# A change to a kernel

A Trainium2 kernel in Tile. Each change is traced through the code before it is run; then its result is given, and at the end why.

## The inputs

From the reference program:

~~~python
D_MODEL = 1024
BATCH = 1
SEQ = 2048
DEPTH = 2
N_MIXERS = 2
N_A_LAYERS = (DEPTH + 1) // 2
N_B_LAYERS = DEPTH // 2
BRANCH = D_MODEL
CONFORMER_K = 31
SHORT_K = 3
ALPHA = (2.0 * DEPTH) ** 0.25
BETA = (8.0 * DEPTH) ** -0.25
LN_EPS = 1e-5
kernel_name = "hybrid_conformer_shortconv_deepnorm_adaln"
_drawn_inputs = setup_inputs
def setup_inputs(seed: int = 0) -> dict:
    key = jax.random.key(seed)
    ks = jax.random.split(key, 20)
    d, e = D_MODEL, BRANCH
    f32 = jnp.float32
    nrm = lambda k, shape, s: jax.random.normal(k, shape, f32) * s
    return {
        "x": nrm(ks[0], (BATCH, SEQ, d), 1.0),
        "c": nrm(ks[1], (BATCH, d), 1.0),
        "ada_w": nrm(ks[2], (DEPTH, d, 3 * d), 0.5 * d ** -0.5),
        "ada_b": nrm(ks[3], (DEPTH, 3 * d), 0.01),
        "a_w_in": nrm(ks[4], (N_A_LAYERS, d, 3 * e), d ** -0.5),
        "a_b_in": nrm(ks[5], (N_A_LAYERS, 3 * e), 0.01),
        "a_conv_w": nrm(ks[6], (N_A_LAYERS, CONFORMER_K, e), CONFORMER_K ** -0.5),
        "a_conv_b": nrm(ks[7], (N_A_LAYERS, e), 0.01),
        "a_ln_g": 1.0 + nrm(ks[8], (N_A_LAYERS, e), 0.02),
        "a_ln_b": nrm(ks[9], (N_A_LAYERS, e), 0.01),
        "a_w_out": nrm(ks[10], (N_A_LAYERS, e, d), BETA * e ** -0.5),
        "a_b_out": nrm(ks[11], (N_A_LAYERS, d), 0.01),
        "b_w_in": nrm(ks[12], (N_B_LAYERS, d, 4 * e), d ** -0.5),
        "b_conv_w": nrm(ks[13], (N_B_LAYERS, SHORT_K, e), SHORT_K ** -0.5),
        "b_w_out": nrm(ks[14], (N_B_LAYERS, e, d), BETA * e ** -0.5),
        "post_ln_g": 1.0 + nrm(ks[15], (DEPTH, d), 0.02),
        "post_ln_b": nrm(ks[16], (DEPTH, d), 0.01),
    }
def setup_inputs(seed=0):
    import zlib
    import numpy as np
    out = dict(_drawn_inputs(seed))
    spreads = {}
    factors = {'ada_b': 8.0,
     'a_b_in': 8.0,
     'a_conv_b': 8.0,
     'a_ln_g': 8.0,
     'a_ln_b': 8.0,
     'a_b_out': 8.0,
     'post_ln_b': 4.099}
    for name, (base, spread) in spreads.items():
        noise = np.random.default_rng([zlib.crc32(name.encode()), seed]).standard_normal(out[name].shape)
        drawn = base * np.exp(spread * noise) if base else spread * noise
        out[name] = __import__('jax').numpy.asarray(drawn.astype(out[name].dtype))
    for name, factor in factors.items():
        out[name] = (out[name] * factor).astype(out[name].dtype)
    return out
~~~

## The kernel

This version passes the check below.

~~~python
from collections import deque
from contextlib import ExitStack
import concourse.bass as bass
import concourse.tile as tile
from concourse import mybir
from concourse.masks import make_identity
from concourse._compat import with_exitstack
F32 = mybir.dt.float32
F32R = mybir.dt.float32r
AF = mybir.ActivationFunctionType
ALU = mybir.AluOpType
PSUM = bass.MemoryType.PSUM
DRAM = bass.MemoryType.DRAM
P = 128
D = 1024
S = 2048
K = D // P
KH = K // 2
T = 512
NT = T // P
NQ = S // T
KA = 31
KB = 3
HA = KA - 1
DEPTH = 2
ALPHA = (2.0 * DEPTH) ** 0.25
EPS = 1e-5
BOOST = 100000
BUFS = dict(u=56, raw=3, s=2, w=5, ta=8, hin=4, acc=3, tv=1, xk=2, uf=6)
BANKS = dict(mm=4, tp=2, conv=2)
RATE = {0: 4, 1: 4, 2: 6}
LEAD = {0: 3, 1: 3, 2: 3, 3: 3}
@with_exitstack
def hybrid_trunk(ctx, tc, x, c, ada_w, ada_b, a_w_in, a_b_in, a_conv_w, a_conv_b,
                 a_ln_g, a_ln_b, a_w_out, a_b_out, b_w_in, b_conv_w, b_w_out,
                 post_ln_g, post_ln_b, out):
    nc = tc.nc
    pool = lambda name, bufs=1, **kw: ctx.enter_context(tc.tile_pool(name=name, bufs=bufs, **kw))
    const = pool("const")
    dram = pool("dram", space=DRAM)
    sb = pool("sb")
    psum = pool("psum", space=PSUM)
    def st(tag, shape, name, dtype=F32):
        return sb.tile(shape, dtype, tag=tag, bufs=BUFS[tag], name=name)
    def bank(tag, name):
        return psum.tile([P, T], F32, tag=tag, bufs=BANKS[tag], name=name)
    chains = {}
    def load(dst, src, chain="w"):
        with ExitStack() as order:
            for key in {"w", chain}:
                if key in chains:
                    order.enter_context(tc.issue_after(chains[key]))
            chains[chain] = nc.sync.dma_start(dst, src).ins
    def store(dst, src):
        nc.sync.dma_start(dst, src)
    urgent = lambda: tc.high_priority(offset=BOOST)
    ident = const.tile([P, P], F32, name="ident")
    make_identity(nc, ident)
    ones = const.tile([P, P], F32, name="ones")
    nc.vector.memset(ones, 1.0)
    mhalf = const.tile([P, 1], F32, name="mhalf")
    nc.gpsimd.memset(mhalf, -0.5)
    half_col = const.tile([P, 1], F32, name="half_col")
    nc.vector.memset(half_col, 0.5)
    col = {}
    cols = lambda v: v.rearrange("(j p) -> j p", p=P)
    first = [("c", cols(c[0]), K),
             ("ada_b0", cols(ada_b[0]), 3 * K)]
    second = [("ada_b1", cols(ada_b[1]), 3 * K),
              ("b_in", cols(a_b_in[0]), 3 * K),
              ("conv_b", cols(a_conv_b[0]), K),
              ("ln_g", cols(a_ln_g[0]), K),
              ("ln_b", cols(a_ln_b[0]), K),
              ("wb", b_conv_w[0].rearrange("k (j p) -> (k j) p", p=P), KB * K)]
    wa = a_conv_w[0].rearrange("k (j p) -> (k j) p", p=P)
    half = KA * K // 2
    def load_columns(gi, g):
        n = sum(r[2] for r in g)
        rt = st("uf", [P, P], f"rt{gi}")
        o = 0
        for key, ap, m in g:
            load(rt[o:o + m, :], ap)
            o += m
        pt = bank("conv", f"ptc{gi}")
        nc.tensor.transpose(pt[:, :n], rt[:n, :], ident[:n, :n])
        ct = const.tile([P, n], F32, name=f"cols{gi}")
        nc.vector.tensor_copy(ct, pt[:, :n])
        o = 0
        for key, ap, m in g:
            col[key] = ct[:, o:o + m]
            o += m
    load_columns(0, first)
    cond = const.tile([P, K], F32, name="cond")
    nc.scalar.activation(cond, col["c"], AF.Silu)
    def wa_col(k, e):
        i = k * K + e
        return col["wa0"][:, i:i + 1] if i < half else col["wa1"][:, i - half:i - half + 1]
    dt_ = lambda shape, name: dram.tile(shape, F32, name=name)
    h_dram = [dt_([P, HA + S], f"h_dram{e}") for e in range(K)]
    z_dram = dt_([NQ, K, P, T], "z_dram")
    acc_dram = dt_([NQ, K, P, T], "acc_dram")
    cc_dram = dt_([NQ, K, P, T], "cc_dram")
    x1_dram = dt_([S, D], "x1_dram")
    gb_dram = dt_([2, P, T], "gb_dram")
    w_dram = [dt_([2, K, P, 2, T], f"w_dram{l}") for l in range(2)]
    zero = const.tile([P, HA], F32, name="zero")
    nc.gpsimd.memset(zero, 0.0)
    for e in range(K):
        store(h_dram[e][:, :HA], zero)
    def split(src, hi, lo, eng=None):
        nc.scalar.copy(hi, src)
        (eng or nc.gpsimd).tensor_tensor(lo, src, hi.bitcast(F32), op=ALU.subtract)
    def u_tile(src, name, eng=None):
        hi = st("u", [P, T], name + "h", F32R)
        lo = st("u", [P, T], name + "l", F32R)
        split(src, hi, lo, eng)
        return hi, lo
    UN = ("b11", "b21", "t1", "t2", "b22", "t3", "t4")
    def u_half(src, sc, hf, i, su, bu, tag, name):
        q = sc * 2 + hf
        xk = st("xk", [P, NT, 2, P], f"xk{name}{hf}_{i}")
        load(xk, src[q * T:(q + 1) * T, 2 * i * P:(2 * i + 2) * P]
             .rearrange("(t p) (b j) -> p t b j", p=P, b=2), "u")
        fs = []
        for b in range(2):
            k = 2 * i + b
            pt = bank("tp", f"ptx{name}{hf}_{k}")
            for t in range(NT):
                nc.tensor.transpose(pt[:, t * P:(t + 1) * P], xk[:, t, b, :], ident)
            f = st(tag, [P, T], f"uf{name}{hf}_{k}")
            with urgent():
                nc.scalar.activation(f, pt, AF.Identity, scale=su(k), bias=bu(k))
            fs.append(f)
        return fs
    def u_first(U, fs, name):
        with urgent():
            U["b11"].append(u_tile(fs[0], name + "b11"))
            U["b21"].append(u_tile(fs[1], name + "b21"))
    def u_second(U, f0, f1, name):
        (b11, b21), (b12, b22) = f0, f1
        tt = lambda o, a, b: nc.vector.tensor_tensor(o, a, b, op=ALU.subtract)
        with urgent():
            tt(b11, b12, b11)
            U["t1"].append(u_tile(b11, name + "t1", nc.vector))
            U["b22"].append(u_tile(b22, name + "b22"))
            tt(b11, b22, b11)
            U["t2"].append(u_tile(b11, name + "t2", nc.vector))
            tt(b12, b22, b12)
            U["t3"].append(u_tile(b12, name + "t3"))
            tt(b22, b21, b11)
            U["t4"].append(u_tile(b22, name + "t4", nc.vector))
    def u_step(U, src, sc, i, su, bu, name):
        f0 = u_half(src, sc, 0, i, su, bu, "uf", name)
        u_first(U, f0, f"{name}{i}")
        f1 = u_half(src, sc, 1, i, su, bu, "uf", name)
        u_second(U, f0, f1, f"{name}{i}")
    kept = {}
    PARTS = (1, 2, 5, 6, 3, 7, 4)
    class Pair:
        def __init__(self, w, key, c0, c1, sc, U, before, after):
            self.w, self.key, self.c0, self.c1, self.sc = w, key, c0, c1, sc
            self.U, self.before, self.after = U, before, after
            self.name = f"{key[0]}{key[1]}_{sc}"
            self.parts, self.t, self.banks = {}, {}, {}
            self.gen = None
        def part(self, p):
            if self.gen is None:
                self.gen = self.make()
            while p not in self.parts:
                next(self.gen)
            return self.parts[p]
        def make(self):
            if self.key in kept:
                for n, p in enumerate(PARTS):
                    wt = st("w", [P, 2, KH, P], f"w{self.name}_{p}", F32R)
                    load(wt.bitcast(F32), kept[self.key][n])
                    self.parts[p] = wt
                    yield
                return
            keep = kept[self.key] = dt_([7, P, 2, KH, P], f"kept{self.name}")
            raws = []
            for j, c in enumerate((self.c0, self.c1)):
                raw = st("raw", [P, K, P], f"raw{self.name}_{j}")
                load(raw, self.w[:, c:c + P].rearrange("(k p) j -> p k j", p=P))
                raws.append(raw.rearrange("p (i b) j -> p b i j", b=2))
            a11, a12, a21, a22 = raws[0][:, 0], raws[0][:, 1], raws[1][:, 0], raws[1][:, 1]
            s = st("s", [P, KH, P], f"s{self.name}")
            tt = nc.gpsimd.tensor_tensor
            for n, p in enumerate(PARTS):
                src = s
                if p == 1:
                    src = a11
                elif p == 2:
                    src = a12
                elif p == 5:
                    tt(s, a21, a22, op=ALU.add)
                elif p == 6:
                    tt(s, s, a11, op=ALU.subtract)
                elif p == 3:
                    tt(s, a12, s, op=ALU.subtract)
                elif p == 7:
                    tt(a11, a11, a21, op=ALU.subtract)
                    src = a11
                else:
                    src = a22
                wt = st("w", [P, 2, KH, P], f"w{self.name}_{p}", F32R)
                split(src, wt[:, 0], wt[:, 1])
                store(keep[n], wt.bitcast(F32))
                self.parts[p] = wt
                yield
        BANK = {1: "x", 6: "x", 7: "x", 4: "x", 2: "y", 5: "z", 3: "z"}
        BLOCK = {1: "b11", 2: "b21", 3: "b22", 4: "t4", 5: "t1", 6: "t2", 7: "t3"}
        def mm(self, p, i):
            b = self.BANK[p]
            if b not in self.banks:
                self.banks[b] = bank("mm", f"p{b}{self.name}")
            ps, wt = self.banks[b], self.part(p)
            uh, ul = self.U[self.BLOCK[p]][i]
            first = p in (1, 2, 5)
            start, stop = first and i == 0, i == KH - 1
            nc.tensor.matmul(ps, wt[:, 0, i], uh, start=start, stop=False,
                             skip_group_check=not first)
            nc.tensor.matmul(ps, wt[:, 0, i], ul, start=False, stop=False,
                             skip_group_check=not first)
            nc.tensor.matmul(ps, wt[:, 1, i], uh, start=False, stop=stop,
                             skip_group_check=not first)
        def evacuate(self, p):
            t, bk = self.t, self.banks
            scale, bias0, bias1 = self.before
            def snap(key, b, scale, bias):
                t[key] = st("ta", [P, T], f"{key}{self.name}")
                if bias is None:
                    nc.scalar.copy(t[key], bk[b])
                else:
                    nc.scalar.activation(t[key], bk[b], AF.Identity, scale=scale, bias=bias)
            def add(key, b, scale):
                if scale == 1.0:
                    nc.vector.tensor_tensor(t[key], bk[b], t[key], op=ALU.add)
                else:
                    nc.vector.scalar_tensor_tensor(out=t[key], in0=bk[b], scalar=scale, in1=t[key],
                                                   op0=ALU.mult, op1=ALU.add)
            with urgent():
                if p == 1:
                    snap("c11", "x", scale, bias0)
                elif p == 6:
                    snap("c12", "x", scale, bias0)
                elif p == 5:
                    snap("c22", "z", 1.0, bias1)
                elif p == 2:
                    add("c11", "y", scale)
                    self.after(self, "c11")
                elif p == 3:
                    add("c12", "z", scale)
                    self.after(self, "c12")
                elif p == 7:
                    add("c22", "x", 1.0)
                    self.after(self, "c22")
                else:
                    self.after(self, "c21")
    def stream(pairs, done=()):
        n = len(pairs)
        seq = [(0, 1), (0, 2), (0, 5), (0, 6)]
        for p in range(n):
            seq += [(p, 3), (p + 1, 1), (p, 7), (p + 1, 2), (p + 1, 5), (p, 4), (p + 1, 6)]
        for p, product in seq:
            if p < n and (p, product) not in done:
                pair = pairs[p]
                for i in range(KH):
                    pair.mm(product, i)
                pair.evacuate(product)
                yield p, product
    mod0 = const.tile([P, KH, 2, 2], F32, name="mod0")
    su0 = lambda k: mod0[:, k // 2, 1, k % 2:k % 2 + 1]
    bu0 = lambda k: mod0[:, k // 2, 0, k % 2:k % 2 + 1]
    ab0 = const.tile([P, 2, K], F32, name="ab0")
    nc.vector.tensor_copy(ab0[:, 0], col["ada_b0"][:, :K])
    nc.vector.tensor_scalar(ab0[:, 1], col["ada_b0"][:, K:2 * K], 1.0, None, op0=ALU.add)
    def modulation_a(i):
        pm = bank("conv", f"pm{i}")
        for m in range(2):
            raws = []
            for jj in range(4):
                raw = st("u", [P, 2, 2 * P], f"adak{i}_{m}_{jj}")
                load(raw, ada_w[0, jj * 2 * P:(jj + 1) * 2 * P,
                                m * D + 2 * i * P:m * D + (2 * i + 2) * P]
                     .rearrange("(j p) n -> p j n", p=P))
                raws.append(raw)
            for b in range(2):
                o = m * 2 + b
                for j in range(K):
                    nc.tensor.matmul(pm[:, o:o + 1], raws[j // 2][:, j % 2, b * P:(b + 1) * P],
                                     cond[:, j:j + 1], start=(j == 0), stop=(j == K - 1))
        with urgent():
            for m in range(2):
                nc.vector.tensor_tensor(mod0[:, i, m], pm[:, 2 * m:2 * m + 2],
                                        ab0[:, m, 2 * i:2 * i + 2], op=ALU.add)
    sh1 = const.tile([P, K], F32, name="sh1")
    sc1 = const.tile([P, K], F32, name="sc1")
    def ada_sum(l, m, h):
        o = m * D + h * T
        acc = None
        for k in range(K):
            raw = st("uf", [P, T], f"adaw{l}_{m}_{h}_{k}")
            load(raw, ada_w[l, k * P:(k + 1) * P, o:o + T], "back")
            nc.scalar.activation(raw, raw, AF.Identity, scale=cond[:, k:k + 1])
            if acc is None:
                acc = raw
            else:
                nc.gpsimd.tensor_tensor(acc, acc, raw, op=ALU.add)
            if k % 2:
                yield
        return acc
    def modulation_b():
        for m, mod in enumerate((sh1, sc1)):
            for h in range(2):
                acc = yield from ada_sum(1, m, h)
                pm = bank("tp", f"pmb{m}_{h}")
                for j in range(4):
                    nc.tensor.matmul(pm[:, j:j + 1], acc[:, j * P:(j + 1) * P], ones[:, :1],
                                     start=True, stop=True)
                o = m * K + h * 4
                nc.vector.tensor_tensor(mod[:, h * 4:(h + 1) * 4], pm[:, :4],
                                        col["ada_b1"][:, o:o + 4], op=ALU.add)
        nc.vector.tensor_scalar(sc1, sc1, 1.0, None, op0=ALU.add)
    def fold_gate(l, w_out, bias=None):
        for h in range(2):
            sl = slice(h * T, (h + 1) * T)
            acc = yield from ada_sum(l, 2, h)
            grow = st("uf", [P, T], f"grow{l}_{h}")
            load(grow, ada_b[l:l + 1, 2 * D + h * T:2 * D + (h + 1) * T].broadcast_to([P, T]), "back")
            pg = bank("tp", f"pg{l}_{h}")
            nc.tensor.matmul(pg, ones, acc, start=True, stop=True)
            nc.vector.tensor_tensor(grow, pg, grow, op=ALU.add)
            nc.gpsimd.tensor_scalar(grow, grow, 1.0 / ALPHA, None, op0=ALU.mult)
            if bias is not None:
                row = st("uf", [P, T], f"gb{l}_{h}")
                load(row, bias[0:1, sl].broadcast_to([P, T]), "back")
                nc.gpsimd.tensor_tensor(row, row, grow, op=ALU.mult)
                store(gb_dram[h], row)
            for k in range(K):
                w = st("uf", [P, T], f"wf{l}_{h}_{k}")
                load(w, w_out[k * P:(k + 1) * P, sl], "back")
                nc.gpsimd.tensor_tensor(w, w, grow, op=ALU.mult)
                wt = st("raw", [P, 2, T], f"wo{l}_{h}_{k}", F32R)
                split(w, wt[:, 0], wt[:, 1])
                store(w_dram[l][h, k], wt.bitcast(F32))
                yield
    todo = deque()
    ready = {}
    stats = {}
    def conv_a(e, q):
        lead = LEAD[q]
        mid = (KA + lead) // 2
        ts = {}
        def begin():
            h = ts["h"] = st("hin", [P, HA + T], f"h{q}_{e}")
            nc.sync.dma_start(h, h_dram[e][:, q * T:q * T + HA + T])
            ts["a"] = bank("conv", f"pca{q}_{e}")
            ts["b"] = bank("conv", f"pcb{q}_{e}")
            acc = ts["acc"] = st("acc", [P, T], f"acc{q}_{e}")
            nc.scalar.activation(ts["b"], h[:, mid:mid + T], AF.Identity, scale=wa_col(mid, e))
            nc.scalar.activation(acc, h[:, :T], AF.Identity, scale=wa_col(0, e),
                                 bias=col["conv_b"][:, e:e + 1])
            for k in range(1, lead):
                part = st("tv", [P, T], f"part{q}_{e}_{k}")
                nc.scalar.activation(part, h[:, k:k + T], AF.Identity, scale=wa_col(k, e))
                nc.gpsimd.tensor_tensor(acc, acc, part, op=ALU.add)
        def tap(k, src, dst):
            nc.vector.scalar_tensor_tensor(out=ts[dst], in0=ts["h"][:, k:k + T],
                                           scalar=wa_col(k, e), in1=ts[src],
                                           op0=ALU.mult, op1=ALU.add)
        def end():
            acc = ts["acc"]
            nc.vector.tensor_tensor(acc, ts["a"], acc, op=ALU.add)
            store(acc_dram[q, e], acc)
            late.append((e, q, acc))
            if len(late) > 1:
                statistics(*late.popleft())
        todo.append(begin)
        todo.append(lambda: (tap(lead, "acc", "a"), tap(mid + 1, "b", "b")))
        for i in range(1, max(mid - lead, KA - mid - 1)):
            if lead + i < mid:
                todo.append(lambda k=lead + i: tap(k, "a", "a"))
            k = mid + 1 + i
            if k < KA:
                todo.append(lambda k=k: tap(k, "b", "acc" if k == KA - 1 else "b"))
        todo.append(end)
    late = deque()
    emitted = [0] * NQ
    def statistics(e, q, acc):
        emitted[q] += 1
        if q not in stats:
            stats[q] = const.tile([P, NT, K, 6], F32, tag="s6", bufs=2, name=f"s6{q}")
        pt = bank("tp", f"pl{q}_{e}")
        for t in range(NT):
            nc.tensor.transpose(pt[:, t * P:(t + 1) * P], acc[:, t * P:(t + 1) * P], ident)
        with urgent():
            for t in range(NT):
                nc.vector.bn_stats(stats[q][:, t, e, :], pt[:, t * P:(t + 1) * P])
    def conv_steps(n):
        for _ in range(min(n, len(todo))):
            todo.popleft()()
    w_in_a, w_in_b = a_w_in[0], b_w_in[0]
    half_b = const.tile([P, 2, K], F32, name="half_b")
    windows = set()
    def after_ag(e, sc):
        def window(pair, key, hf):
            q = sc * 2 + hf
            store(h_dram[e][:, HA + q * T:HA + (q + 1) * T], pair.t[key])
            windows.add((e, q))
        def after(pair, key):
            t = pair.t
            hb = half_b[:, 1, e:e + 1]
            if key == "c22":
                nc.scalar.activation(t["c22"], t["c22"], AF.Tanh, scale=0.5, bias=hb)
                nc.vector.scalar_tensor_tensor(out=t["c22"], in0=t["c22"], scalar=1.0, in1=t["c12"],
                                               op0=ALU.add, op1=ALU.mult)
                window(pair, "c22", 1)
            elif key == "c21":
                t["c21"] = st("ta", [P, T], f"c21{pair.name}")
                nc.scalar.activation(t["c21"], pair.banks["x"], AF.Tanh, scale=0.5, bias=hb)
                nc.vector.scalar_tensor_tensor(out=t["c21"], in0=t["c21"], scalar=1.0, in1=t["c11"],
                                               op0=ALU.add, op1=ALU.mult)
                window(pair, "c21", 0)
        return after
    def after_zz(e, sc):
        def after(pair, key):
            t = pair.t
            hf = int(key in ("c12", "c22"))
            if key == "c21":
                t["c21"] = st("ta", [P, T], f"c21{pair.name}")
                nc.scalar.activation(t["c21"], pair.banks["x"], AF.Silu,
                                     bias=col["b_in"][:, 2 * K + e + 1:2 * K + e + 2])
            else:
                nc.scalar.activation(t[key], t[key], AF.Silu)
            store(z_dram[sc * 2 + hf, e + int(key in ("c21", "c22"))], t[key])
        return after
    def pairs_a(sc, U):
        bias = lambda m, e: col["b_in"][:, m * K + e:m * K + e + 1]
        res = []
        for e in range(K):
            res.append(Pair(w_in_a, ("a", e), e * P, D + e * P, sc, U,
                            (0.5, half_b[:, 0, e:e + 1], None), after_ag(e, sc)))
            if e % 2:
                f = e - 1
                res.append(Pair(w_in_a, ("z", f), 2 * D + f * P, 2 * D + e * P, sc, U,
                                (1.0, bias(2, f), bias(2, e)), after_zz(f, sc)))
        return res
    def a_norm(q, gs):
        mv = const.tile([P, 2, NT], F32, tag="mvn", bufs=2, name=f"mv{q}")
        sb_ = const.tile([P, 2, NT], F32, tag="sbn", bufs=2, name=f"sb{q}")
        with urgent():
            for t in range(NT):
                nc.vector.bn_aggr(mv[:, :, t], stats[q][:, t])
            nc.gpsimd.tensor_scalar(sb_[:, 1], mv[:, 1], EPS, None, op0=ALU.add)
            nc.gpsimd.tensor_tensor(sb_[:, 0], sb_[:, 1], mhalf.broadcast_to([P, NT]), op=ALU.pow)
            nc.vector.scalar_tensor_tensor(out=sb_[:, 1], in0=mv[:, 0], scalar=-1.0, in1=sb_[:, 0],
                                           op0=ALU.mult, op1=ALU.mult)
        rows = []
        for i in range(2):
            pt = bank("tp", f"pb{q}_{i}")
            with urgent():
                for t in range(NT):
                    nc.tensor.transpose(pt[:, t * P:(t + 1) * P],
                                        sb_[:, i, t:t + 1].broadcast_to([P, P]), ident)
            rows.append(pt)
        yield
        for e in range(K):
            v = st("uf", [P, T], f"v{q}_{e}")
            load(v, acc_dram[q, e], "n")
            zz = st("uf", [P, T], f"zz{q}_{e}")
            load(zz, z_dram[q, e], "n")
            with urgent():
                nc.vector.tensor_tensor(v, rows[0], v, op=ALU.mult)
                nc.vector.tensor_tensor(v, rows[1], v, op=ALU.add)
                nc.scalar.activation(v, v, AF.Silu, scale=col["ln_g"][:, e:e + 1],
                                     bias=col["ln_b"][:, e:e + 1])
                nc.gpsimd.tensor_tensor(v, v, zz, op=ALU.mult)
                gs.append(u_tile(v, f"ga{q}_{e}"))
            if e % 2:
                yield
    def b_gate(q, gs):
        for e in range(K):
            v = st("uf", [P, T], f"vb{q}_{e}")
            load(v, cc_dram[q, e], "n")
            with urgent():
                gs.append(u_tile(v, f"gb{q}_{e}", nc.vector if e % 2 else nc.gpsimd))
    def row_tiles(name, src):
        ts = []
        for h in range(2):
            r = st("u", [P, T], f"{name}_{h}")
            load(r, src(h), "r")
            ts.append(r)
        return ts
    def mixer_out(q, l, gs):
        wide = lambda ap: (lambda h: ap[:, h * T:(h + 1) * T].broadcast_to([P, T]))
        g = row_tiles(f"g{l}_{q}", wide(post_ln_g[l:l + 1, :]))
        b = row_tiles(f"b{l}_{q}", wide(post_ln_b[l:l + 1, :]))
        src, dst = ((x, x1_dram), (x1_dram, out))[l]
        if l == 0:
            gb = row_tiles(f"gb{q}", lambda h: gb_dram[h])
        rts, s6s, late_ = {}, [], deque()
        def residual(t, h):
            rt = rts[t, h] = st("ta", [P, T], f"r{l}_{q}_{t}_{h}")
            load(rt, src[q * T + t * P:q * T + (t + 1) * P, h * T:(h + 1) * T], "r")
            if l == 0:
                nc.gpsimd.tensor_tensor(rt, rt, gb[h], op=ALU.add)
            if h == 0:
                s6s.append(const.tile([P, 2, 6], F32, tag="s6o", bufs=5, name=f"s6{l}_{q}_{t}"))
        def finish(t, rs, mv):
            eng = nc.gpsimd if l == 0 else nc.vector
            nb = const.tile([P, 1], F32, tag="nb", bufs=6, name=f"nb{l}_{q}_{t}")
            nc.vector.scalar_tensor_tensor(out=nb, in0=mv[:, 0:1], scalar=-1.0, in1=rs,
                                           op0=ALU.mult, op1=ALU.mult)
            for h in range(2):
                r = rts[t, h]
                eng = nc.gpsimd if (t + h) % 2 else nc.vector
                nc.scalar.activation(r, r, AF.Identity, scale=rs, bias=nb)
                eng.tensor_tensor(r, r, g[h], op=ALU.mult)
                eng.tensor_tensor(r, r, b[h], op=ALU.add)
                store(dst[q * T + t * P:q * T + (t + 1) * P, h * T:(h + 1) * T], r)
        for t in range(NT):
            residual(t, 0)
        for h in range(2):
            pss = [bank("mm", f"po{l}_{q}_{h}_{t}") for t in range(NT)]
            for k in range(K):
                wt = st("w", [P, 2, T], f"wr{l}_{q}_{h}_{k}", F32R)
                load(wt.bitcast(F32), w_dram[l][h, k])
                gh, gl = gs[k]
                for t in range(NT):
                    sl = slice(t * P, (t + 1) * P)
                    nc.tensor.matmul(pss[t], gh[:, sl], wt[:, 0], start=(k == 0), stop=False)
                    nc.tensor.matmul(pss[t], gh[:, sl], wt[:, 1], start=False, stop=False)
                    nc.tensor.matmul(pss[t], gl[:, sl], wt[:, 0], start=False, stop=(k == K - 1))
                if h == 0 and k >= 4:
                    residual(k - 4, 1)
                yield
            for t in range(NT):
                r = rts[t, h]
                with urgent():
                    nc.vector.tensor_tensor(r, pss[t], r, op=ALU.add)
                    nc.vector.bn_stats(s6s[t][:, h, :], r)
                    if h == 1:
                        mv = const.tile([P, 2], F32, tag="mv", bufs=6, name=f"mv{l}_{q}_{t}")
                        nc.vector.bn_aggr(mv, s6s[t])
                        rs = const.tile([P, 1], F32, tag="rs", bufs=6, name=f"rs{l}_{q}_{t}")
                        nc.gpsimd.tensor_scalar(rs, mv[:, 1:2], EPS / ALPHA ** 2, None, op0=ALU.add)
                        nc.gpsimd.tensor_tensor(rs, rs, mhalf, op=ALU.pow)
                        finish(t, rs, mv)
    halo_b = const.tile([P, K, KB - 1], F32, name="halo_b")
    nc.gpsimd.memset(halo_b, 0.0)
    cc_tiles = {}
    def after_cv(e, sc):
        wbc = lambda k: col["wb"][:, k * K + e:k * K + e + 1]
        def conv(pair, hb, hf):
            nc.gpsimd.tensor_copy(hb[:, :KB - 1], halo_b[:, e, :])
            nc.gpsimd.tensor_copy(halo_b[:, e, :], hb[:, T:])
            cc = cc_tiles[e, sc, hf] = st("ta", [P, T], f"cc{pair.name}_{hf}")
            nc.scalar.activation(cc, hb[:, :T], AF.Identity, scale=wbc(0))
            for k in range(1, KB):
                nc.vector.scalar_tensor_tensor(out=cc, in0=hb[:, k:k + T], scalar=wbc(k),
                                               in1=cc, op0=ALU.mult, op1=ALU.add)
        def after(pair, key):
            t = pair.t
            if key == "c22":
                hb = t["hb1"] = st("hin", [P, HA + T], f"hb1{pair.name}")[:, :KB - 1 + T]
                nc.gpsimd.tensor_tensor(hb[:, KB - 1:], t["c12"], t["c22"], op=ALU.mult)
            elif key == "c21":
                hb = st("hin", [P, HA + T], f"hb0{pair.name}")[:, :KB - 1 + T]
                nc.vector.tensor_tensor(hb[:, KB - 1:], pair.banks["x"], t["c11"], op=ALU.mult)
                conv(pair, hb, 0)
                conv(pair, t["hb1"], 1)
        return after
    def after_zb(e, sc):
        def after(pair, key):
            t = pair.t
            hf = int(key in ("c12", "c22"))
            if key in ("c11", "c12"):
                nc.scalar.activation(t[key], t[key], AF.Silu)
                if key == "c12":
                    for hf in range(2):
                        cc = cc_tiles[e, sc, hf]
                        nc.gpsimd.tensor_tensor(cc, cc, t[f"c1{hf + 1}"], op=ALU.mult)
                return
            cc = cc_tiles[e, sc, hf]
            if key == "c22":
                nc.gpsimd.tensor_tensor(cc, cc, t[key], op=ALU.mult)
            else:
                nc.vector.tensor_tensor(cc, pair.banks["x"], cc, op=ALU.mult)
            store(cc_dram[sc * 2 + hf, e], cc)
        return after
    def pairs_b(sc, U):
        res = []
        for e in range(K):
            res.append(Pair(w_in_b, ("c", e), D + e * P, 2 * D + e * P, sc, U,
                            (1.0, None, None), after_cv(e, sc)))
            res.append(Pair(w_in_b, ("b", e), 3 * D + e * P, e * P, sc, U,
                            (1.0, None, None), after_zb(e, sc)))
        return res
    US = {(l, sc): {n: [] for n in UN} for l in range(2) for sc in range(2)}
    col1 = lambda t: (lambda k: t[:, k:k + 1])
    gs = {(l, q): [] for l in range(2) for q in range(NQ)}
    wanted = deque([(e, q) for e in range(K) for q in (0, 1)] +
                   [(e, q) for q in (2, 3) for e in range(K)])
    def queue_convs():
        while wanted and wanted[0] in windows:
            conv_a(*wanted.popleft())
    for i in range(KH):
        modulation_a(i)
        if i == 0:
            load_columns(1, second)
            nc.vector.tensor_scalar(half_b[:, 0], col["b_in"][:, :K], 0.5, None, op0=ALU.mult)
            nc.vector.tensor_scalar(half_b[:, 1], col["b_in"][:, K:2 * K], 0.5, None, op0=ALU.mult)
            pa = pairs_a(0, US[0, 0]) + pairs_a(1, US[0, 1])
        u_step(US[0, 0], x, 0, i, su0, bu0, "ua0")
        if i == 0:
            for p in (1, 2, 5):
                pa[0].part(p)
        if i == 1:
            load_columns(2, [("wa0", wa[:half], half)])
            load_columns(3, [("wa1", wa[half:], KA * K - half)])
        for p in (1, 2, 5):
            pa[0].mm(p, i)
    done = {(0, 1), (0, 2), (0, 5)}
    for n, p in sorted(done):
        pa[n].evacuate(p)
    def background():
        yield from fold_gate(0, a_w_out[0], a_b_out)
        yield from modulation_b()
        yield from fold_gate(1, b_w_out[0])
    back = background()
    n_a = len(pa) // 2
    for p, product in stream(pa, done):
        sc = int(p >= n_a)
        queue_convs()
        conv_steps(RATE[sc])
        if (p, product) == (n_a - 1, 1):
            for i in range(KH):
                u_step(US[0, 1], x, 1, i, su0, bu0, "ua1")
        if p >= n_a:
            next(back, None)
    for _ in back:
        pass
    queue_convs()
    def steps(gen, rate):
        for _ in gen:
            conv_steps(rate)
    def out_a(q, rate=2):
        steps(a_norm(q, gs[0, q]), rate)
        steps(mixer_out(q, 0, gs[0, q]), rate)
    def out_b(q, rate=2):
        b_gate(q, gs[1, q])
        steps(mixer_out(q, 1, gs[1, q]), rate)
    def need(q):
        while emitted[q] < K:
            if todo:
                conv_steps(1)
            else:
                statistics(*late.popleft())
    def b_first(sc):
        fs = []
        for i in range(KH):
            f = u_half(x1_dram, sc, 0, i, col1(sc1), col1(sh1), "u", f"ub{sc}")
            u_first(US[1, sc], f, f"ub{sc}{i}")
            fs.append(f)
        return fs
    def b_second(sc, fs):
        for i in range(KH):
            f = u_half(x1_dram, sc, 1, i, col1(sc1), col1(sh1), "uf", f"ub{sc}")
            u_second(US[1, sc], fs[i], f, f"ub{sc}{i}")
    def in_b(sc, fs):
        pairs = pairs_b(sc, US[1, sc])
        for p in (1, 2):
            pairs[0].part(p)
        b_second(sc, fs)
        for p, product in stream(pairs):
            conv_steps(RATE[2])
    need(0)
    out_a(0)
    need(1)
    steps(a_norm(1, gs[0, 1]), 2)
    fs = b_first(0)
    steps(mixer_out(1, 0, gs[0, 1]), 2)
    in_b(0, fs)
    out_b(0)
    need(2)
    out_a(2)
    need(3)
    steps(a_norm(3, gs[0, 3]), 2)
    fs = b_first(1)
    steps(mixer_out(3, 0, gs[0, 3]), 2)
    out_b(1)
    in_b(1, fs)
    out_b(2)
    out_b(3)
_INS = ["x", "c", "ada_w", "ada_b", "a_w_in", "a_b_in", "a_conv_w", "a_conv_b", "a_ln_g", "a_ln_b",
        "a_w_out", "a_b_out", "b_w_in", "b_conv_w", "b_w_out", "post_ln_g", "post_ln_b"]
def kernel(**inputs):
    import numpy as _np
    import concourse.bacc as _bacc
    import concourse.tile as _tile
    from concourse import mybir as _mybir
    from concourse.bass_utils import run_bass_kernel_spmd as _run
    nc = _bacc.Bacc("TRN2", target_bir_lowering=False, num_devices=1)
    arrays, args = {}, []
    for name in _INS:
        a = _np.ascontiguousarray(inputs[name])
        if name == "x":
            a = a.reshape(S, D)
        arrays[f"in_{name}_dram"] = a
        args.append(nc.dram_tensor(f"in_{name}_dram", a.shape, _mybir.dt.from_np(a.dtype),
                                   kind="ExternalInput").ap())
    args.append(nc.dram_tensor("out_0_dram", (S, D), F32, kind="ExternalOutput").ap())
    with _tile.TileContext(nc, schedule_with_timeline_sim=True) as tc:
        hybrid_trunk(tc, *args)
    r = _run(nc, [arrays], core_ids=[0])
    return r.results[0]["out_0_dram"].reshape(1, S, D)
~~~

## The check

Each version is built for the chip and then run in the instruction-level simulator with its race detector on. The run must end, and the outputs must be finite and agree with the reference within bounds. A version can fail by a data race, a semaphore race, a deadlock, NaN or inf, wrong values, a read of memory that it has not written, or a refusal by the build. The simulator fills memory that was never written with NaN and refuses most reads of bytes that still belong to an earlier tile. Tile gives a tile its slot at its first write; tiles of one tag take their slots in the order in which the code first writes them, while other ready work may be reordered; a deadlock over slots is found when the kernel is built.

## Change 1, to the kernel above

~~~diff
--- before.py
+++ after.py
@@ -26,7 +26,7 @@
 ALPHA = (2.0 * DEPTH) ** 0.25
 EPS = 1e-5
 BOOST = 100000
-BUFS = dict(u=56, raw=3, s=2, w=5, ta=8, hin=4, acc=3, tv=1, xk=2, uf=6)
+BUFS = dict(u=56, raw=4, s=1, w=5, ta=8, hin=3, acc=3, tv=1, xk=2, uf=6)
 BANKS = dict(mm=4, tp=2, conv=2)
 RATE = {0: 4, 1: 4, 2: 6}
 LEAD = {0: 3, 1: 3, 2: 3, 3: 3}
@@ -116,7 +116,7 @@
         split(src, hi, lo, eng)
         return hi, lo
     UN = ("b11", "b21", "t1", "t2", "b22", "t3", "t4")
-    def u_half(src, sc, hf, i, su, bu, tag, name):
+    def u_half(src, sc, hf, i, su, bu, name):
         q = sc * 2 + hf
         xk = st("xk", [P, NT, 2, P], f"xk{name}{hf}_{i}")
         load(xk, src[q * T:(q + 1) * T, 2 * i * P:(2 * i + 2) * P]
@@ -127,7 +127,7 @@
             pt = bank("tp", f"ptx{name}{hf}_{k}")
             for t in range(NT):
                 nc.tensor.transpose(pt[:, t * P:(t + 1) * P], xk[:, t, b, :], ident)
-            f = st(tag, [P, T], f"uf{name}{hf}_{k}")
+            f = st("uf", [P, T], f"uf{name}{hf}_{k}")
             with urgent():
                 nc.scalar.activation(f, pt, AF.Identity, scale=su(k), bias=bu(k))
             fs.append(f)
@@ -147,12 +147,13 @@
             U["t2"].append(u_tile(b11, name + "t2", nc.vector))
             tt(b12, b22, b12)
             U["t3"].append(u_tile(b12, name + "t3"))
-            tt(b22, b21, b11)
-            U["t4"].append(u_tile(b22, name + "t4", nc.vector))
+            t4 = st("uf", [P, T], f"{name}t4")
+            tt(t4, b21, b11)
+            U["t4"].append(u_tile(t4, name + "t4", nc.vector))
     def u_step(U, src, sc, i, su, bu, name):
-        f0 = u_half(src, sc, 0, i, su, bu, "uf", name)
+        f0 = u_half(src, sc, 0, i, su, bu, name)
         u_first(U, f0, f"{name}{i}")
-        f1 = u_half(src, sc, 1, i, su, bu, "uf", name)
+        f1 = u_half(src, sc, 1, i, su, bu, name)
         u_second(U, f0, f1, f"{name}{i}")
     kept = {}
     PARTS = (1, 2, 5, 6, 3, 7, 4)
@@ -341,9 +342,10 @@
                 w = st("uf", [P, T], f"wf{l}_{h}_{k}")
                 load(w, w_out[k * P:(k + 1) * P, sl], "back")
                 nc.gpsimd.tensor_tensor(w, w, grow, op=ALU.mult)
-                wt = st("raw", [P, 2, T], f"wo{l}_{h}_{k}", F32R)
-                split(w, wt[:, 0], wt[:, 1])
-                store(w_dram[l][h, k], wt.bitcast(F32))
+                hi = st("uf", [P, T], f"wo{l}_{h}_{k}", F32R)
+                split(w, hi, w.bitcast(F32R))
+                store(w_dram[l][h, k, :, 0], hi.bitcast(F32))
+                store(w_dram[l][h, k, :, 1], w)
                 yield
     todo = deque()
     ready = {}
@@ -475,7 +477,7 @@
                 nc.vector.tensor_tensor(v, rows[1], v, op=ALU.add)
                 nc.scalar.activation(v, v, AF.Silu, scale=col["ln_g"][:, e:e + 1],
                                      bias=col["ln_b"][:, e:e + 1])
-                nc.gpsimd.tensor_tensor(v, v, zz, op=ALU.mult)
+                nc.vector.tensor_tensor(v, v, zz, op=ALU.mult)
                 gs.append(u_tile(v, f"ga{q}_{e}"))
             if e % 2:
                 yield
@@ -492,7 +494,7 @@
             load(r, src(h), "r")
             ts.append(r)
         return ts
-    def mixer_out(q, l, gs):
+    def mixer_out(q, l, gs, fs=None):
         wide = lambda ap: (lambda h: ap[:, h * T:(h + 1) * T].broadcast_to([P, T]))
         g = row_tiles(f"g{l}_{q}", wide(post_ln_g[l:l + 1, :]))
         b = row_tiles(f"b{l}_{q}", wide(post_ln_b[l:l + 1, :]))
@@ -504,7 +506,8 @@
             rt = rts[t, h] = st("ta", [P, T], f"r{l}_{q}_{t}_{h}")
             load(rt, src[q * T + t * P:q * T + (t + 1) * P, h * T:(h + 1) * T], "r")
             if l == 0:
-                nc.gpsimd.tensor_tensor(rt, rt, gb[h], op=ALU.add)
+                with urgent():
+                    nc.gpsimd.tensor_tensor(rt, rt, gb[h], op=ALU.add)
             if h == 0:
                 s6s.append(const.tile([P, 2, 6], F32, tag="s6o", bufs=5, name=f"s6{l}_{q}_{t}"))
         def finish(t, rs, mv):
@@ -519,21 +522,38 @@
                 eng.tensor_tensor(r, r, g[h], op=ALU.mult)
                 eng.tensor_tensor(r, r, b[h], op=ALU.add)
                 store(dst[q * T + t * P:q * T + (t + 1) * P, h * T:(h + 1) * T], r)
+            for h in range(2) if l == 0 else ():
+                pt = bank("tp", f"ptx{q}_{t}_{h}")
+                for j in range(4):
+                    nc.tensor.transpose(pt[:, j * P:(j + 1) * P],
+                                        rts[t, h][:, j * P:(j + 1) * P], ident)
+                for j in range(4):
+                    k = h * 4 + j
+                    nc.scalar.activation(fs[k][:, t * P:(t + 1) * P], pt[:, j * P:(j + 1) * P],
+                                         AF.Identity, scale=sc1[:, k:k + 1], bias=sh1[:, k:k + 1])
         for t in range(NT):
             residual(t, 0)
+        yield
         for h in range(2):
             pss = [bank("mm", f"po{l}_{q}_{h}_{t}") for t in range(NT)]
-            for k in range(K):
-                wt = st("w", [P, 2, T], f"wr{l}_{q}_{h}_{k}", F32R)
-                load(wt.bitcast(F32), w_dram[l][h, k])
-                gh, gl = gs[k]
+            ws = {}
+            ks = [[k] for k in range(K)]
+            if h == 1:
+                ks[4:] = [[4, 5, 6, 7]]
+            for group in ks:
+                for k in group:
+                    ws[k] = st("w", [P, 2, T], f"wr{l}_{q}_{h}_{k}", F32R)
+                    load(ws[k].bitcast(F32), w_dram[l][h, k])
                 for t in range(NT):
-                    sl = slice(t * P, (t + 1) * P)
-                    nc.tensor.matmul(pss[t], gh[:, sl], wt[:, 0], start=(k == 0), stop=False)
-                    nc.tensor.matmul(pss[t], gh[:, sl], wt[:, 1], start=False, stop=False)
-                    nc.tensor.matmul(pss[t], gl[:, sl], wt[:, 0], start=False, stop=(k == K - 1))
-                if h == 0 and k >= 4:
-                    residual(k - 4, 1)
+                    for k in group:
+                        sl = slice(t * P, (t + 1) * P)
+                        (gh, gl), wt = gs[k], ws[k]
+                        nc.tensor.matmul(pss[t], gh[:, sl], wt[:, 0], start=(k == 0), stop=False)
+                        nc.tensor.matmul(pss[t], gh[:, sl], wt[:, 1], start=False, stop=False)
+                        nc.tensor.matmul(pss[t], gl[:, sl], wt[:, 0], start=False,
+                                         stop=(k == K - 1))
+                if h == 0 and group[0] >= 4:
+                    residual(group[0] - 4, 1)
                 yield
             for t in range(NT):
                 r = rts[t, h]
@@ -627,7 +647,6 @@
     def background():
         yield from fold_gate(0, a_w_out[0], a_b_out)
         yield from modulation_b()
-        yield from fold_gate(1, b_w_out[0])
     back = background()
     n_a = len(pa) // 2
     for p, product in stream(pa, done):
@@ -645,52 +664,47 @@
     def steps(gen, rate):
         for _ in gen:
             conv_steps(rate)
-    def out_a(q, rate=2):
-        steps(a_norm(q, gs[0, q]), rate)
-        steps(mixer_out(q, 0, gs[0, q]), rate)
-    def out_b(q, rate=2):
-        b_gate(q, gs[1, q])
-        steps(mixer_out(q, 1, gs[1, q]), rate)
     def need(q):
         while emitted[q] < K:
             if todo:
                 conv_steps(1)
             else:
                 statistics(*late.popleft())
-    def b_first(sc):
-        fs = []
+    fu = {}
+    def out_a(q, rate=2):
+        need(q)
+        fu[q] = [st("u", [P, T], f"ub{q}_{k}") for k in range(K)]
+        outs = mixer_out(q, 0, gs[0, q], fu[q])
+        next(outs)
+        steps(a_norm(q, gs[0, q]), rate)
+        steps(outs, rate)
+        sc = q // 2
         for i in range(KH):
-            f = u_half(x1_dram, sc, 0, i, col1(sc1), col1(sh1), "u", f"ub{sc}")
-            u_first(US[1, sc], f, f"ub{sc}{i}")
-            fs.append(f)
-        return fs
-    def b_second(sc, fs):
-        for i in range(KH):
-            f = u_half(x1_dram, sc, 1, i, col1(sc1), col1(sh1), "uf", f"ub{sc}")
-            u_second(US[1, sc], fs[i], f, f"ub{sc}{i}")
-    def in_b(sc, fs):
-        pairs = pairs_b(sc, US[1, sc])
-        for p in (1, 2):
-            pairs[0].part(p)
-        b_second(sc, fs)
-        for p, product in stream(pairs):
+            if q % 2 == 0:
+                u_first(US[1, sc], fu[q][2 * i:2 * i + 2], f"ub{sc}{i}")
+            else:
+                u_second(US[1, sc], fu[q - 1][2 * i:2 * i + 2], fu[q][2 * i:2 * i + 2],
+                         f"ub{sc}{i}")
+    def out_b(q, rate=2):
+        outs = mixer_out(q, 1, gs[1, q])
+        next(outs)
+        b_gate(q, gs[1, q])
+        steps(outs, rate)
+    def in_b(sc, back=()):
+        back = iter(back)
+        for p, product in stream(pairs_b(sc, US[1, sc])):
             conv_steps(RATE[2])
-    need(0)
+            next(back, None)
+        for _ in back:
+            pass
     out_a(0)
-    need(1)
-    steps(a_norm(1, gs[0, 1]), 2)
-    fs = b_first(0)
-    steps(mixer_out(1, 0, gs[0, 1]), 2)
-    in_b(0, fs)
+    out_a(1)
+    in_b(0, fold_gate(1, b_w_out[0]))
     out_b(0)
-    need(2)
     out_a(2)
-    need(3)
-    steps(a_norm(3, gs[0, 3]), 2)
-    fs = b_first(1)
-    steps(mixer_out(3, 0, gs[0, 3]), 2)
+    out_a(3)
     out_b(1)
-    in_b(1, fs)
+    in_b(1)
     out_b(2)
     out_b(3)
 _INS = ["x", "c", "ada_w", "ada_b", "a_w_in", "a_b_in", "a_conv_w", "a_conv_b", "a_ln_g", "a_ln_b",
~~~

### Trace

1. Hunks in order.
- `BUFS`: `raw` 3 to 4, `s` 2 to 1, `hin` 4 to 3; `u=56` unchanged.
- `u_half` loses `tag`, so `f` is always `uf`.
- `u_second`: the `t4` source is a new `uf` tile instead of `b22` in place.
- `fold_gate`: `hi` in `uf`, the low part in place in `w`, two stores to `w_dram`.
- `a_norm`: the product with `zz` moves to the vector engine.
- `mixer_out`: takes `fs`, adds urgent to the residual add, adds transposes through `tp` and activations into `fs`, adds an early `yield`, and groups k = 4..7 for h = 1.
- `background` drops `fold_gate(1)`, which moves into `in_b(0)`.
- `out_a` is rebuilt with `fu` (8 `u` tiles) and calls `u_first`/`u_second` itself; the final order is `out_a(0), out_a(1), in_b(0), out_b(0), out_a(2), out_a(3), out_b(1), in_b(1), out_b(2), out_b(3)`.

2. Space. `raw` is 8·128·4 = 4096 B, `s` 2048 B, `hin` 542·4 = 2168 B per partition. With `hin` padded to 2176 B, the change is +4096 − 2048 − 2176 = −128 B, so the pools shrink slightly.

3. `s` with one slot. Can pair p+1 write `s` while pair p still needs it? `stream` gives (p,3), (p+1,1), (p,7), (p+1,2), (p+1,5). The last reader of pair p's `s` is the split for part 3, written before pair p+1's first `s` write at part 5. The `w` slot for part 3 also precedes. One slot suffices.

4. `hin` with three slots in `in_b(0)`. `hb1` is held from product 7 to product 4, with up to 18 conv steps between, and a conv is 16 steps. `h` tiles taken in between are released by taps that need only conv banks and `acc`, nothing from `hb0`. `hb0` then gets its slot. Closed.

5. `fold_gate` in place. `split(w, hi, w.bitcast(F32R))` copies `w` to `hi` on ScalarE, then GpSimd subtracts elementwise over the same addresses. The writer reads `hi`, so it follows the copy. `w_dram[l][h, k, :, 0]` is [P, T], and the later load takes the same [P, 2, T] layout. All operands are SBUF, so GpSimd is legal. `uf` holds `grow`, `w` and `hi` per trip, with 6 slots. The `ua1` steps run at (n_a−1, 1), before any `next(back)`, so their five `uf` tiles do not meet `grow`.

6. `a_norm` multiply: `v` and `zz` are both SBUF on VectorE; legal. The two instructions that read PSUM each take one PSUM input, as the Trainium skill's PSUM page allows at most one per VectorE instruction.

7. New transposes in `finish`. `rts[t, h]` is [128, 512]; four 128-column transposes fill one `tp` bank (2 KiB). `fs[k][:, t*P:(t+1)*P]` is written for t = 0..3 and k = 0..7, so all columns are filled before `u_first` reads them. The layout is d on partitions and sequence on columns, the same as `u_half` gave. `sc1` and `sh1` come from `modulation_b`, drained before `out_a(0)`. For l = 1 the loop is over `()`. Statistics tiles waiting for an `s6` slot can hold `tp` banks, but the `bn_aggr` that releases the slot needs no bank.

8. Grouped weights. For h = 1 the group 4..7 needs four `w` tiles together, out of five slots. Start is at k = 0 and stop at k = 7 on each `pss[t]`. Per bank t the accumulation is still k in order. Fits.

9. `u` slots in the first half. `out_a(0)`: 6 rows + 16 `gs` + 8 `fu[0]` = 30; then `u_first` makes 4·2·2 = 16. `out_a(1)`: `fu[0]` 8 + first 16 + rows 6 + `gs` 16 + `fu[1]` 8 = 54 of 56. After the mixer, 32 remain. Each `u_second` adds 10 and frees 4: 38, 44, 50 after i = 0, 1, 2. At i = 3: t1, b22, t2 bring it to 56. Does t3 stick? `tt(b12, b22, b12)` is the last use of source `b22`, freeing one for t3's high; `tt(t4, b21, b11)` goes to `uf` and frees two; t3's low and then t4 follow. The end state is 16 + 40 = 56 tiles, all slots full. `in_b(0)` follows directly and takes no `u` slot, so its matmuls drain the set before `out_b(0)` writes its rows.

10. `u` slots in the second half, same count, different successor. `out_a(3)` ends with `u_second(US[1, 1], ...)` for i = 0..3, so again 7 names · 4 · 2 = 56 tiles are live. `BLOCK` reads every one of them, but only in `in_b(1)`. The next call is `out_b(1)`, not `in_b(1)`. Its `next(outs)` runs `row_tiles`, which writes four `u` tiles, and `b_gate(1, ...)` writes 16 more. Where could slots come from? `fu[2]` and `fu[3]` are already dead, and the 56 are what remains without them. Earlier `gs` and rows are released too. The first row tile `g1_1_0` has no slot until a matmul of `in_b(1)` finishes with some U block.

11. Can `in_b(1)` be moved ahead? It needs `bank("mm", ...)`, whose first write must follow that of the earlier `mm` tiles `po1_1_0_0..3` and `po1_1_1_0..3`. The `po1_1` matmuls read `gs[1, 1]`, which need `u` slots behind the rows. Its parts also need `w` slots: the mixer's 16 `wr1_1` tiles come first with 5 slots, each released only after those same matmuls. So `out_b(1)` waits for `u` slots held by `US[1, 1]`, and the readers of `US[1, 1]` wait for `mm` and `w` slots behind `out_b(1)`. The replaced code held only 16 first-half blocks and 8 source tiles there, since `b_second` stood inside `in_b(1)`.

12. Could `u_second`'s writes come after the rows instead? Tiles of one tag are first written in code order, and `out_a(3)` stands before `out_b(1)`; the urgent block only brings them earlier. The cycle does not depend on timing.

13. Weighing: no unordered access, illegal operand or unwritten read appears in steps 2 to 9. The cycle over `u`, `mm` and `w` in steps 10 and 11 occurs on every schedule and is met while the kernel is being built, so the forecast is a deadlock over slots.

Verdict before the run: it deadlocks (chance of passing: 4 in 100).

### Result

The version deadlocked.

~~~text
DeadlockException: Deadlock detected!
Tile wr1_1_0_5_11478 (needed by I-11479, InstDMACopy from kernel.py::53) is waiting for a slot of tag 'w' of pool 'sb' (bufs=5); all of that tag's slots are held by wr1_1_0_0_11406, wr1_1_0_1_11420, wr1_1_0_2_11434, wr1_1_0_3_11448, wr1_1_0_4_11462.
Tile g1_1_0_11334 (needed by I-11335, InstDMACopy from kernel.py::53) is waiting for a slot of tag 'u' of pool 'sb' (bufs=56); all of that tag's slots are held by ub10b11h_10650, ub10b11l_10651, ub10b21h_10654, ub10b21l_10655, ub10b22h_11239, ub10b22l_11240, ub10t1h_11235, ub10t1l_11236, ub10t2h_11244, ub10t2l_11245, ub10t3h_11249, ub10t3l_11250, ub10t4h_11255, ub10t4l_11256, ub11b11h_10658, ub11b11l_10659, ub11b21h_10662, ub11b21l_10663, ub11b22h_11264, ub11b22l_11265, ub11t1h_11260, ub11t1l_11261, ub11t2h_11269, ub11t2l_11270, ub11t3h_11274, ub11t3l_11275, ub11t4h_11280, ub11t4l_11281, ub12b [cut]
Tile vb1_6_11390 (needed by I-11391, InstDMACopy from kernel.py::53) is waiting for a slot of tag 'uf' of pool 'sb' (bufs=6); all of that tag's slots are held by vb1_0_11354, vb1_1_11360, vb1_2_11366, vb1_3_11372, vb1_4_11378, vb1_5_11384.
If the tiles on a line above must be live at the same time, raise bufs= for their tag or give some of them another tag.
  line 728, in kernel: with _tile.TileContext(nc, schedule_with_timeline_sim=True) as tc:
~~~

## Trying a fix

Steps 10 and 11 found it: `g1_1_0` waits at `u` (bufs=56), whose printed holders are `ub1...` blocks with the list cut; `wr1_1_0_5` (`w`, 5) and `vb1_6` (`uf`, 6) wait behind that mixer. Calling `out_b(1)` before `out_a(3)` avoids the full set.

~~~diff
--- before.py
+++ after.py
@@ -703,6 +703,6 @@
     out_b(0)
     out_a(2)
+    out_b(1)
     out_a(3)
-    out_b(1)
     in_b(1)
     out_b(2)
~~~

At `out_b(1)` the live `u` tiles are then `fu[2]` 8 and first blocks 16; 4 rows and 16 `gs` make 44. Its matmuls and `finish` free those 20, `out_a(3)` peaks at 54 and then 56, and `in_b(1)` follows directly, as in the first half. `cc_dram` for q = 1 is complete after `in_b(0)`. Conv steps shift earlier, and races or values hidden behind the failed build remain the risk. Chance of passing: 87 in 100.

The patched version passed the check.

The run confirms that the build finds slots once `out_b(1)` precedes `out_a(3)`, and that values and ordering pass; the patched version was not run on a chip. The patch cures the fault. "Conv steps shift earlier" is false: at most 448 remain before `in_b(0)`, which offers 112 · 6 = 672.

## Why change 1 failed

The deciding rule comes from the check's description: tiles of one tag are first written in code order, so a later tile of a tag cannot pass a waiting one of the same tag. Before the change, `b_second` stood inside `in_b`, so `out_b(1)` met 16 first-half blocks and 8 source tiles: 24, and 44 with its 4 rows and 16 gates, of 56. The grouping of `ks` does not bear on it.

On a chip. The build stops while the instructions are being ordered, so no program exists and nothing reaches a chip.

The trace in hindsight. Step 10 decided it, and step 11 closed the ring through `w`. The message shows all five `w` slots held by the waiting mixer's tiles; that the `w` tiles of `in_b(1)` come behind them follows from the code order. The `mm` banks that step 11 also names are absent from the printed message. Step 4 has a false number, "a conv is 16 steps". With `lead` 3 and `mid` 17 the queue gets `begin`, one tap pair, 13 plus 12 single taps and `end`, which is 28. Its 18 steps between products 7 and 4 is right, and its conclusion about `hin` is not affected. Step 9's sums recount correctly (54, then 38, 44, 50, 56). The patched version gives the second half the same pattern, with `in_b(1)` directly behind the full set, and it passed.

To carry over. When a change finishes a set of long-lived tiles earlier, count the tag's live tiles at the next consumer in code order: if the set leaves fewer slots than that consumer must hold at once, and the set's readers need slots of a tag, as here of `w`, all of which that consumer's own tiles, first in code order, hold until it has run, the build deadlocks. Here the set left none of the 56.
